# A change to a kernel

A Trainium2 kernel in Tile. Each change is traced through the code before it is run; then its result is given, and at the end why.

## The inputs

From the reference program:

~~~python
D_MODEL = 1024
BATCH = 1
SEQ = 1024
DEPTH = 1
HEAD_DIM = 64
HEADS_PER_GROUP = 8
DILATED_GROUPS = ((128, 1), (512, 4), (2048, 16))
N_GROUPS = len(DILATED_GROUPS)
N_ATTN_HEADS = N_GROUPS * HEADS_PER_GROUP
ATTN_W = N_ATTN_HEADS * HEAD_DIM
ATTN_OUT_W = HEADS_PER_GROUP * HEAD_DIM
BLOCK = 128
REL_BUCKETS = 32
REL_MAX_DISTANCE = 2048
CONV_CHANNELS = D_MODEL
CONV_WIDTH = 31
FFN_HIDDEN = -(-8 * D_MODEL // (3 * 256)) * 256
IN_W = 3 * ATTN_W + 2 * CONV_CHANNELS + 2 * D_MODEL
RMS_EPS = 1e-6
LN_EPS = 1e-5
NEG_INF = -1e30
kernel_name = "hybrid_dilated_attn_conformer_conv_gated_block"
_drawn_inputs = setup_inputs
def setup_inputs(seed: int = 0) -> dict:
    key = jax.random.key(seed)
    ks = jax.random.split(key, 20)
    f32 = jnp.float32
    def nrm(k, shape, scale):
        return jax.random.normal(k, shape, f32) * scale
    def gain(k, shape):
        return 1.0 + 0.05 * jax.random.normal(k, shape, f32)
    return {
        "x": jax.random.normal(ks[0], (BATCH, SEQ, D_MODEL), f32),
        "rel_bias_table": nrm(ks[1], (REL_BUCKETS, N_ATTN_HEADS), 0.2),
        "g_pre_mix": gain(ks[2], (DEPTH, D_MODEL)),
        "w_in": nrm(ks[3], (DEPTH, D_MODEL, IN_W), D_MODEL ** -0.5),
        "b_glu": nrm(ks[4], (DEPTH, 2 * CONV_CHANNELS), 0.02),
        "w_dw": nrm(ks[5], (DEPTH, CONV_WIDTH, CONV_CHANNELS), CONV_WIDTH ** -0.5),
        "b_dw": nrm(ks[6], (DEPTH, CONV_CHANNELS), 0.02),
        "g_conv_ln": gain(ks[7], (DEPTH, CONV_CHANNELS)),
        "b_conv_ln": nrm(ks[8], (DEPTH, CONV_CHANNELS), 0.02),
        "w_conv_out": nrm(ks[9], (DEPTH, CONV_CHANNELS, D_MODEL), CONV_CHANNELS ** -0.5),
        "b_conv_out": nrm(ks[10], (DEPTH, D_MODEL), 0.02),
        "w_attn_out": nrm(ks[11], (DEPTH, ATTN_OUT_W, D_MODEL), ATTN_OUT_W ** -0.5),
        "w_mix_out": nrm(ks[12], (DEPTH, D_MODEL, D_MODEL), D_MODEL ** -0.5),
        "g_post_mix": gain(ks[13], (DEPTH, D_MODEL)),
        "g_pre_ffn": gain(ks[14], (DEPTH, D_MODEL)),
        "w_ffn_in": nrm(ks[15], (DEPTH, D_MODEL, 2 * FFN_HIDDEN), D_MODEL ** -0.5),
        "w_ffn_out": nrm(ks[16], (DEPTH, FFN_HIDDEN, D_MODEL), FFN_HIDDEN ** -0.5),
        "g_post_ffn": gain(ks[17], (DEPTH, D_MODEL)),
    }
def setup_inputs(seed=0):
    import zlib
    import numpy as np
    out = dict(_drawn_inputs(seed))
    spreads = {}
    factors = {'b_glu': 3.046, 'b_conv_ln': 3.637}
    for name, (base, spread) in spreads.items():
        noise = np.random.default_rng([zlib.crc32(name.encode()), seed]).standard_normal(out[name].shape)
        drawn = base * np.exp(spread * noise) if base else spread * noise
        out[name] = __import__('jax').numpy.asarray(drawn.astype(out[name].dtype))
    for name, factor in factors.items():
        out[name] = (out[name] * factor).astype(out[name].dtype)
    return out
~~~

## The kernel

This version passes the check below. Parts that the changes do not touch are left out, as marked.

~~~python
from contextlib import ExitStack
from collections import deque
import math
import concourse.bass as bass
import concourse.tile as tile
from concourse import mybir
from concourse._compat import with_exitstack
F32 = mybir.dt.float32
# ... lines 9 to 14 stand in the diff
H = 512
FF = 2816
FT = FF // 128
TAPS = 31
DILS = (1, 4, 8)
SPAN = 128
NEG = -1e30
# ... lines 22 to 28 stand in the diff
PLAIN = 2
LAST = 5
NSLOT = 45
NHALF = 10
C_PRE, C_BU, C_BG, C_DW, C_BDW = 0, 8, 16, 24, 24 + 8 * TAPS
C_GLN = C_BDW + 8
C_BLN, C_BCO, C_POST, C_PREF, C_POSTF = (C_GLN + 8 * (i + 1) for i in range(5))
NPAR = C_POSTF + 8
def f(ap):
    return ap.bitcast(F32)
class Build:
    def __init__(self, ctx, tc, aps):
        self.tc, self.nc = tc, tc.nc
        self.__dict__.update(aps)
        self.small = ctx.enter_context(tc.tile_pool(name="small", bufs=1))
        self.pool = ctx.enter_context(tc.tile_pool(name="big", bufs=1))
        self.pctx = None
        self.dram = ctx.enter_context(tc.tile_pool(name="dr", bufs=1, space=bass.MemoryType.DRAM))
        ctx.enter_context(tc.manual_schedule())
        self.uid = 0
        self.gens = []
        self.raw, self.hl, self.pieces, self.plan = {}, {}, deque(), {}
        self.jobs, self.sent, self.queued = [], 0, 0
        self.wsplit = self.nc.vector
    def slot(self, dt=F32, shape=None):
        self.uid += 1
        return self.pool.tile(shape or [128, 1024], dt, tag="b", bufs=NSLOT, name=f"b{self.uid}")
    def half(self, dt=F32):
        self.uid += 1
        return self.pool.tile([128, 512], dt, tag="c", bufs=NHALF, name=f"c{self.uid}")
    def banks(self, **tags):
# ... lines 60 to 63 left out
        self.psum = self.pctx.enter_context(self.tc.tile_pool(
            name=f"ps{self.uid}", bufs=1, space=bass.MemoryType.PSUM, reuse_waits="tile"))
        self.tags = tags
    def bank(self, tag="g"):
        self.uid += 1
        return self.psum.tile([128, 512], F32, tag=tag, bufs=self.tags[tag], name=f"p{self.uid}")
# ... lines 70 to 72 left out
    def bg(self, g):
        e = [g, 0]
        self.gens.append(e)
        return e
    ticks = 0
    def tick(self):
# ... lines 79 to 83 left out
        for e in list(self.gens):
# ... lines 85 to 89 left out
            except StopIteration:
                self.gens.remove(e)
    fine, RATE, credit = None, RV, 0
    def beat(self):
# ... lines 94 to 96 left out
        while self.credit >= 1 and self.fine is not None:
# ... lines 98 to 100 left out
    def finish(self, e):
        if e in self.gens:
            for _ in e[0]:
                pass
            self.gens.remove(e)
# ... lines 106 to 108 left out
    def flush(self, i):
        while any(p[0] <= i for p in self.pieces):
            self.one_piece()
    def load_ahead(self, i):
        while self.sent < min(len(self.jobs), i + 1):
            j = self.sent
            src, n, _ = self.jobs[j]
            self.raw[j] = self.slot()
            self.nc.sync.dma_start(self.raw[j][:, :n], src)
            self.sent += 1
    def part(self, i, c):
        nc = self.nc
        n = self.jobs[i][1]
        s = slice(c * n // 2, (c + 1) * n // 2)
        if c == 0:
            self.hl[i] = (self.slot(F32R), self.slot(F32R))
        hi, lo = self.hl[i]
        r = self.raw[i]
        nc.scalar.copy(hi[:, s], r[:, s])
        (nc.vector if c == 0 else self.wsplit).tensor_tensor(lo[:, s], r[:, s], f(hi[:, s]), op=OP.subtract)
        if c == 1:
            del self.raw[i]
    def both(self, x):
        hi, lo = self.slot(F32R), self.slot(F32R)
        self.nc.scalar.copy(hi, x)
        self.wsplit.tensor_tensor(lo, x, f(hi), op=OP.subtract)
        return hi, lo
    def quarters(self, i, c):
# ... lines 137 to 142 left out
        add = self.wsplit.tensor_tensor
        l, r = slice(0, H), slice(H, 2 * H)
# ... lines 145 to 147 left out
        elif c == 1:
# ... lines 149 to 151 left out
        elif c == 2:
            h, w = self.both(self.s12)
            o["S1"], o["S2"] = (h[:, l], w[:, l]), (h[:, r], w[:, r])
        elif c == 3:
# ... lines 156 to 159 left out
        elif c == 4:
# ... lines 161 to 163 left out
        else:
            x = self.slot(F32R)
            nc.scalar.copy(x[:, l], a22)
            add(x[:, r], a22, f(x[:, l]), op=OP.subtract)
            o["A22"] = (x[:, l], x[:, r])
            del self.raw[i], self.raw[i - 1], self.hl[i]
    def queue_split(self, i):
        while self.queued < min(self.sent, i + 1):
            j = self.queued
            if self.jobs[j][2] == "row2":
                for c in range(3):
                    self.pieces.append((j, lambda j=j, c=c: self.quarters(j, c)))
            elif self.jobs[j][2] != "row1":
                for c in range(2):
                    self.pieces.append((j, lambda j=j, c=c: self.part(j, c)))
            self.queued += 1
    ahead = 0
    def weights(self, i):
        J = self.jobs
        def after(j):
            j += 1
            while j + 1 < len(J) and J[j + 1][2] in ("second", "row2"):
                j += 1
            return j
        j = after(i - 1) if i == 0 or J[i][2] not in ("second", "row2") else i
        j = after(j)
        j += self.ahead
        self.load_ahead(after(j))
# ... lines 192 to 194 left out
    def timed(self, now, then, load, split):
# ... lines 196 to 198 left out
        self.plan.setdefault(self.ticks + load, []).append(lambda: self.load_ahead(then[-1]))
        self.plan.setdefault(self.ticks + split, []).append(lambda: self.queue_split(then[-1]))
        return [self.hl.pop(i) for i in now]
    def pair(self, i):
# ... lines 203 to 208 left out
        if n < len(J) and J[n][2] == "row1":
            todo += [(LD, lambda: self.load_ahead(n + 1))]
            todo += [(k, lambda c=c: self.quarters(n + 1, c)) for c, k in enumerate(PC)]
            self.queued = n + 2
        elif n < len(J):
            todo += [(5, lambda: self.load_ahead(n + 1)), (20, lambda: self.queue_split(n + 1))]
        for k, s in todo:
            self.plan.setdefault(t + k, []).append(s)
        return self.hl[i]
    def unit(self, w, rhs, nk):
        nc = self.nc
        ps = self.bank()
        hi, lo = w
        for kt in range(nk):
            a, b = rhs(kt)
            s = slice(kt * 128, (kt + 1) * 128)
            nc.tensor.matmul(ps, hi[:, s], a, start=kt == 0, stop=False)
            self.beat()
            nc.tensor.matmul(ps, hi[:, s], b, start=False, stop=False)
            self.beat()
            nc.tensor.matmul(ps, lo[:, s], a, start=False, stop=kt == nk - 1)
# ... lines 230 to 232 left out
    def prod(self, ps, w, rhs, first, last):
        nc = self.nc
        hi, lo = w
        for kt in range(4):
            a, b = rhs[kt]
            s = slice(kt * 128, (kt + 1) * 128)
            nc.tensor.matmul(ps, hi[:, s], a, start=first and kt == 0, stop=False, skip_group_check=True)
            nc.tensor.matmul(ps, hi[:, s], b, start=False, stop=False, skip_group_check=True)
            nc.tensor.matmul(ps, lo[:, s], a, start=False, stop=kt == 3, skip_group_check=True)
            self.tick()
    def winograd(self, W, T, f11, f12, f21, f22):
        nc = self.nc
        X, Z = self.bank(), self.bank()
        x1, x2, v1 = self.half(), self.half(), self.half()
        self.prod(X, W["A11"], T["B11"], True, False)
        nc.scalar.copy(x1, X)
        self.prod(Z, W["A12"], T["B21"], True, True)
        rest = f11(Z, x1)
        Z = x1 = None
        self.prod(X, W["S2"], T["T2"], False, False)
        nc.scalar.copy(x2, X)
        V = self.bank()
        if rest:
            rest()
        self.prod(V, W["S1"], T["T1"], True, False)
        nc.scalar.copy(v1, V)
        self.prod(X, W["S3"], T["T3"], False, False)
        rest = f22(X, v1)
        v1 = None
        self.prod(V, W["S4"], T["B22"], False, True)
        if rest:
            rest()
        rest = f12(V, x2)
        V = x2 = None
        self.prod(X, W["A22"], T["T4"], False, True)
        if rest:
            rest()
        f21(X)
    def quarter_sums(self, B, blocks):
        nc = self.nc
        T = {n: [] for n in ("T1", "T2", "T3", "T4")}
        def keep(name, x):
            x = self.split(x, H)
            T[name].append((x[:, :H], x[:, H:]))
        last = None
        for i in range(4):
# ... lines 279 to 282 left out
            if last is not None:
                keep("T4", last)
                last = None
# ... lines 286 to 291 left out
            last = t1
# ... lines 293 to 296 left out
        last = None
        T["B11"], T["B21"], T["B22"] = blocks
        self.T = T
    def rstd(self, acc, n, eps_col):
        nc = self.nc
        nt = n // 128
        ps = self.bank("s")
# ... lines 304 to 306 left out
        st = self.tiny(8, "st", 2)
# ... lines 308 to 323 left out
    def consts(self):
# ... lines 325 to 327 left out
        self.ident = self.small.tile([128, 128], F32, name="ident")
# ... lines 329 to 343 left out
    def bias_lines(self):
        nc = self.nc
        self.rep = []
        def load(g):
            oh = self.slot()
            nc.sync.dma_start(oh[0:33, :384], self.p_onehot[g])
            return oh
        nxt = load(0)
        yield 10
        for g in range(3):
            oh, nxt = nxt, load(g + 1) if g < 2 else None
# ... lines 355 to 367 left out
    def bias_tile(self, g, hp):
        nc = self.nc
        bt = self.half()
        rep = self.rep[g]
        base = rep.offset + 2 * hp * 128 * 384
        nc.sync.dma_start(bt.rearrange("p (h c) -> p h c", h=2),
                          bass.AP(tensor=rep.tensor, offset=base + 127,
                                  ap=[[383, 128], [128 * 384, 2], [1, 256]]))
        return bt
    def start(self, jobs):
# ... lines 378 to 384 left out
        for hf in range(2):
# ... lines 386 to 391 left out
        for kt in range(2, KT):
# ... lines 393 to 395 left out
        self.hH, self.hL, acc = [], [], None
        for kt in range(KT):
            hi, lo = self.slot(F32R), self.slot(F32R)
# ... lines 399 to 412 left out
            self.hH.append(hi)
            self.hL.append(lo)
        for i in jobs:
            del self.raw[i]
        self.load_ahead(jobs[-1] + 2)
        self.queue_split(jobs[-1] + 2)
        norm = self.rstd(acc, T, self.eps_rms)
        pb = None
        for kt in range(KT):
            s = slice(kt * 128, (kt + 1) * 128)
            for i in range(n):
                for a, b in ((W[i][0], self.hH), (W[i][0], self.hL), (W[i][1], self.hH)):
                    for hf in range(2):
                        nc.tensor.matmul(banks[i][hf], a[:, s], b[kt][:, hf * H:(hf + 1) * H],
                                         start=kt == 0 and a is W[i][0] and b is self.hH,
                                         stop=kt == KT - 1 and a is W[i][1])
                self.tick()
            if kt == KT - 3:
                next(norm)
            if kt == KT - 2:
# ... lines 433 to 437 left out
        for hf in range(2):
            nc.scalar.copy(self.rs[:, hf * H:(hf + 1) * H], pb[hf])
        self.xs = xs
        return banks
    def renorm(self):
        nc = self.nc
        nh, nl = [], []
        for kt in range(KT + 1):
            if kt < KT:
                nh.append(self.slot(F32R))
                x = self.xs[kt]
                nc.vector.scalar_tensor_tensor(x, x, self.col(C_PRE + kt), self.rs, op0=OP.mult, op1=OP.mult)
                nc.scalar.copy(nh[kt], x)
                yield 1
            if kt:
                nl.append(self.slot(F32R))
                nc.vector.tensor_tensor(nl[-1], self.xs[kt - 1], f(nh[kt - 1]), op=OP.subtract)
                yield 2
        self.new = nh, nl
    def h_rhs(self, hf):
        s = slice(hf * H, (hf + 1) * H)
        return lambda kt: (self.hH[kt][:, s], self.hL[kt][:, s])
    def gate_out(self, j, sg, hf, ps, raw):
        nc = self.nc
        s = sg[:, hf * H:(hf + 1) * H]
        if raw:
            nc.vector.tensor_tensor(s, ps, self.rs[:, hf * H:(hf + 1) * H], op=OP.mult)
            ps = s
        nc.scalar.activation(s, ps, AF.Sigmoid, bias=self.col(C_BG + j))
    def glu_out(self, j, sg, hf, ps, raw):
        nc = self.nc
        s = sg[:, hf * H:(hf + 1) * H]
        if raw:
            t = self.half()
            nc.vector.tensor_tensor(t, ps, self.rs[:, hf * H:(hf + 1) * H], op=OP.mult)
            ps = t
        nc.vector.scalar_tensor_tensor(s, ps, self.col(C_BU + j), s, op0=OP.add, op1=OP.mult)
    def gate(self, j, job, raw=False):
        w = self.weights(job)
        sg = self.slot()
        for hf in range(2):
            self.gate_out(j, sg, hf, self.unit(w, self.h_rhs(hf), KT), raw)
        return sg
    def glu(self, j, job, sg, raw=False):
        w = self.weights(job)
        for hf in range(2):
            self.glu_out(j, sg, hf, self.unit(w, self.h_rhs(hf), KT), raw)
# ... lines 485 to 487 left out
    def conv_consts(self):
# ... lines 489 to 493 left out
        nc.vector.tensor_scalar(self.bias2, self.par[:, C_BDW:C_BDW + 8], 2.0, None, op0=OP.mult)
    def conv(self):
# ... lines 496 to 501 left out
        nxt = fetch(0)
        yield 0
        for b in range(8):
            while self.un <= b:
                yield 0
            u = nxt
# ... lines 508 to 510 left out
            nxt = None
            x = u.rearrange("p (m e) -> p e m", e=2)
            s = self.half()
            nc.vector.tensor_tensor(s, x[:, 0], x[:, 1], op=OP.add)
            src = (x[:, 0], x[:, 1], s)
            A = [self.bank("cv") for _ in range(3)]
            for j in range(16):
                if j == 8 and b < 7 and self.un > b + 1:
                    nxt = fetch(b + 1)
                w = (self.lag(b, 2 * j), self.lag(b, 2 * j + 1) if j < 15 else None,
                     self.pairs[:, b, j:j + 1] if j < 15 else self.lag(b, 30))
                for i in range(3):
                    if w[i] is None:
                        continue
                    if j == 0 and i == 1:
                        nc.vector.tensor_scalar(A[i], src[i], w[i], None, op0=OP.mult)
                    elif j == 0:
                        nc.vector.tensor_scalar(A[i], src[i], w[i], self.col(C_BDW + b) if i == 0 else
                                                self.bias2[:, b:b + 1], op0=OP.mult, op1=OP.add)
                    else:
                        nc.vector.scalar_tensor_tensor(A[i][:, j:], src[i][:, :H - j], w[i], A[i][:, j:],
                                                       op0=OP.mult, op1=OP.add)
                    yield self.conv_gap
            u = x = src = None
            o = self.slot()
            nc.scalar.copy(s, A[0])
            nc.scalar.copy(o[:, 0:1], A[0][:, 0:1])
# ... lines 538 to 540 left out
            nc.vector.tensor_tensor(o[:, H:], A[2], s, op=OP.subtract)
# ... lines 542 to 554 left out
    def half_out(self, dst, hf, x):
        self.nc.sync.dma_start(dst[:, hf * H:(hf + 1) * H], x)
    def glu_pair(self, j, job):
# ... lines 558 to 568 left out
        def f12(z, x):
            nc.vector.tensor_tensor(x, z, x, op=OP.add)
            def rest():
                sigmoid(x)
                nc.vector.scalar_tensor_tensor(x, s[1], -1.0, x, op0=OP.mult, op1=OP.mult)
# ... lines 574 to 576 left out
        def f21(x):
            u = self.half()
            nc.scalar.activation(u, x, AF.Identity, scale=-1.0, bias=self.col(C_BU + j))
            nc.vector.tensor_tensor(u, u, s[0], op=OP.mult)
            self.half_out(self.d_u[j], 0, u)
            self.un = j + 1
        self.winograd(self.pair(job), self.T, f11, f12, f21, f22)
    def gate_pair(self, dst, job):
        nc = self.nc
        def row1(hf):
            def g(z, x):
                nc.vector.tensor_tensor(x, z, x, op=OP.add)
                def rest():
                    nc.scalar.activation(x, x, AF.Sigmoid)
                    self.half_out(dst[0], hf, x)
                return rest
            return g
        def f22(x, v):
            nc.vector.tensor_tensor(v, x, v, op=OP.add)
            def rest():
                nc.scalar.activation(v, v, AF.Sigmoid, scale=-1.0)
                self.half_out(dst[1], 1, v)
            return rest
        def f21(x):
            o = self.half()
            nc.scalar.activation(o, x, AF.Sigmoid, scale=-1.0)
            self.half_out(dst[1], 0, o)
        self.winograd(self.pair(job), self.T, row1(0), row1(1), f21, f22)
    def qk_pair(self, g, hp, job):
        nc = self.nc
        dil = DILS[g]
        kh, kl, qh, ql = self.d_qk[g, hp]
        def perm(t):
            return t if dil == 1 else t.rearrange("p (c m) -> p m c", c=dil)
        def nat(t):
            return t if dil == 1 else t.rearrange("p (m c) -> p m c", c=dil)
        def out(dst, hf, t):
            if dil == 1:
                self.half_out(dst, hf, t)
            else:
                nc.sync.dma_start(dst.rearrange("p (c h m) -> p c h m", c=dil, h=2)[:, :, hf],
                                  t.rearrange("p (c m) -> p c m", c=dil))
        def parts(y, hf, dh, dl, scale):
            h = self.half(F32R)
            if scale is None:
                nc.scalar.copy(h, y)
                nc.vector.tensor_tensor(y.bitcast(F32R), y, f(h), op=OP.subtract)
            else:
                nc.scalar.activation(h, y, AF.Copy, scale=scale)
                nc.vector.scalar_tensor_tensor(y.bitcast(F32R), y, scale, f(h), op0=OP.mult, op1=OP.subtract)
            out(dh, hf, f(h))
            out(dl, hf, y)
        def row1(hf):
            def g(z, x):
                y = self.half()
                nc.vector.tensor_tensor(perm(y), nat(z), nat(x), op=OP.add)
                return lambda: parts(y, hf, kh, kl, None)
            return g
        def f22(x, v):
            y = self.half()
            nc.vector.tensor_tensor(perm(y), nat(x), nat(v), op=OP.add)
            return lambda: parts(y, 1, qh, ql, -0.125)
        def f21(x):
            h, l = self.half(F32R), self.half(F32R)
            nc.scalar.activation(perm(h), nat(x), AF.Copy, scale=-0.125)
            nc.vector.scalar_tensor_tensor(perm(l), nat(x), -0.125, perm(f(h)), op0=OP.mult, op1=OP.subtract)
            out(qh, 0, f(h))
            out(ql, 0, f(l))
        self.winograd(self.pair(job), self.T, row1(0), row1(1), f21, f22)
    def stacks(self, g, hp):
        nc = self.nc
        kh, kl, qh, ql = self.d_qk[g, hp]
# ... lines 649 to 693 stand in the diff
        order = [(g, hp) for g in range(3) for hp in range(4)]
        nxt, cur, u = self.stacks(*order.pop(0)), None, 8
# ... lines 696 to 723 stand in the diff
            blocks = [u - 1, u] if u % 2 else [u]
        else:
            blocks = [u]
        w0 = min(blocks[0], 6) if len(blocks) == 2 else (u // 2) * 2
# ... lines 728 to 738 stand in the diff
        st = p[5][:, u, :]
        nm = self.tiny(2, "nm", 4)
        for hh in range(2):
            nc.vector.tensor_tensor_reduce(sp[:, hh * 256:hh * 256 + n], ps[:, hh * 256 + d:hh * 256 + d + n],
                                           bt[:, hh * 256 + 256 - n:(hh + 1) * 256], 1.0, -3e38, OP.add, OP.max,
                                           st[:, hh:hh + 1])
        nc.vector.tensor_scalar(nm, st[:, 0:2], -1.0, None, op0=OP.mult)
        a.update(g=g, hp=hp, u=u, blocks=blocks, sp=sp, V=V, nm=nm, st=p[5], n=n)
    def att_e(self, a):
        nc = self.nc
        sp, n, u = a["sp"], a["n"], a["u"]
        for hh in range(2):
            nc.scalar.activation(sp[:, hh * 256:hh * 256 + n], sp[:, hh * 256:hh * 256 + n], AF.Exp,
                                 bias=a["nm"][:, hh:hh + 1], accum_out=a["st"][:, u, 2 + hh:3 + hh])
        if u == 7:
            self.tokens_out(a["g"], self.d_st[a["g"]][:, a["hp"], :], a["st"])
    def tokens_out(self, g, dst, src):
        if g == 0:
            d = dst.rearrange("(u p) e -> p u e", p=128)
            self.nc.sync.dma_start(d, src)
        elif g == 1:
            d = dst.rearrange("(b p c) e -> b p c e", b=2, c=4)
            for b in range(2):
                self.nc.sync.dma_start(d[b], src[:, b::2, :])
        else:
            d = dst.rearrange("(p u) e -> p u e", u=8)
            self.nc.sync.dma_start(d, src)
    def att_t(self, a):
        nc = self.nc
        nb = len(a["blocks"])
        ps = self.bank("t")
        for hh in range(2):
            for kb in range(nb):
# ... lines 772 to 804 stand in the diff
        sw = self.slot()
        st = sw[:, :384].rearrange("p (g t h e) -> p g t h e", g=3, t=8, h=4)
# ... lines 807 to 829 stand in the diff
        sc = self.slot()
        def v(i):
            return sc[:, i * 64:(i + 1) * 64].rearrange("p (t h e) -> p t h e", t=8, h=4)
        w = sc[:, 512:704].rearrange("p (t g h e) -> p g t h e", t=8, g=3, h=4)
        nc.vector.tensor_tensor(v(0), st[:, 0, :, :, 0:2], st[:, 1, :, :, 0:2], op=OP.max)
        nc.vector.tensor_tensor(v(0), v(0), st[:, 2, :, :, 0:2], op=OP.max)
        for g in range(3):
            nc.vector.tensor_tensor(v(1 + g), st[:, g, :, :, 0:2], v(0), op=OP.subtract)
        nc.scalar.activation(sc[:, 64:256], sc[:, 64:256], AF.Exp)
        yield 2
        for g in range(3):
            nc.vector.tensor_tensor(v(4 + g), st[:, g, :, :, 2:4], v(1 + g), op=OP.mult)
        nc.vector.tensor_tensor(v(4), v(4), v(5), op=OP.add)
        nc.vector.tensor_tensor(v(4), v(4), v(6), op=OP.add)
# ... lines 844 to 881 stand in the diff
        nc.scalar.copy(s[:, :n], src)
        nc.vector.tensor_tensor(s[:, 512:512 + n], src, f(s[:, :n]), op=OP.subtract)
        return s
    def rhs(self, ops):
        return lambda kt: (ops[kt][:, :512], ops[kt][:, 512:])
    def conv_norm(self):
        nc = self.nc
        ones = self.tiny(128, "ones", 1)
        nc.vector.memset(ones, 1.0 / D)
        mean = self.slot()
        A = []
        def load():
            A.append(self.slot())
            nc.sync.dma_start(A[-1], self.d_conv[len(A) - 1])
        for _ in range(4):
            load()
        yield 3
        for hf in range(2):
            s = slice(hf * H, (hf + 1) * H)
            ps = self.bank("s")
            nc.tensor.matmul(ps, ones, self.csum[:, s], start=True, stop=True)
            nc.scalar.copy(mean[:, s], ps)
# ... lines 904 to 906 left out
        for b in range(10):
            if b < 4:
                load()
            if b < 8:
                nc.vector.tensor_tensor(A[b], A[b], mean, op=OP.subtract)
            if 0 < b < 9:
                q.append(self.slot())
# ... lines 914 to 921 left out
        pb = yield from self.rstd(q[0], T, self.eps_ln)
        rs = self.slot()
        for hf in range(2):
            nc.scalar.copy(rs[:, hf * H:(hf + 1) * H], pb[hf])
        q = None
        for b in range(9):
            if b < 8:
                nc.vector.tensor_tensor(A[b], A[b], rs, op=OP.mult)
# ... lines 930 to 936 left out
    def conv_split(self):
        self.cop = [[], []]
        nc = self.nc
        def load(i):
            hf, b = divmod(i, 8)
            x = self.half()
            nc.sync.dma_start(x, self.d_act[b][:, hf * H:(hf + 1) * H])
            return x
        x = [load(i) for i in range(5)]
        yield 8
        for i in range(16):
            self.cop[i // 8].append(self.split(x.pop(0), H))
            if i < 11:
                x.append(load(i + 5))
            yield 1
            while i == 7 and self.hH is not None:
                yield 0
    def rstd_rows(self, m, e):
# ... lines 955 to 960 left out
        nc.vector.scalar_tensor_tensor(t, r, r, a, op0=OP.mult, op1=OP.mult)
        nc.vector.tensor_scalar(t, t, -0.5, 1.5, op0=OP.mult, op1=OP.add)
        nc.vector.tensor_tensor(r, r, t, op=OP.mult)
        return r
    def residual(self, banks, x, gain, out, gap=0):
# ... lines 966 to 973 left out
        for nh in range(2):
            s = slice(nh * H, (nh + 1) * H)
            nc.vector.scalar_tensor_tensor(out[:, s], banks[nh], r, gain[:, s], op0=OP.mult, op1=OP.mult)
            yield gap
        for nh in range(2):
            s = slice(nh * H, (nh + 1) * H)
            nc.vector.tensor_tensor(out[:, s], out[:, s], x[nh], op=OP.add)
            yield gap
    def mix_norm(self, tt, banks, x):
        nc = self.nc
        x2 = self.slot()
        yield from self.residual(banks, x, self.g_mix, x2)
# ... lines 986 to 992 left out
        self.hn[tt // 4].append(hn)
        if tt % 4 == 3:
            yield 12
            op, y = [], None
            for kt in range(8):
                ps = self.bank("s")
                for i in range(4):
                    nc.tensor.transpose(ps[:, i * 128:(i + 1) * 128], self.hn[tt // 4][i][:, kt * 128:(kt + 1) * 128], self.ident)
                if y is not None:
                    op.append(self.split(y, H))
# ... lines 1003 to 1006 left out
                self.h2f[tt // 4].append(y)
                yield 1
            op.append(self.split(y, H))
            self.h2[tt // 4] = op
            self.hn[tt // 4] = None
    def row_gain(self, src):
        g = self.slot()
        self.nc.sync.dma_start(g, bass.AP(tensor=src.tensor, offset=src.offset, ap=[[0, 128], [1, D]]))
        return g
def build(ctx, tc, aps):
    B = Build(ctx, tc, aps)
# ... lines 1018 to 1020 left out
    def job(src, n=1024, kind=""):
        J.append((src, n, kind))
# ... lines 1023 to 1027 left out
        return job(w_in[b], kind="row2")
    glu_jobs = [(job(w_in[NG + j]), job(w_in[NU + j])) for j in range(FIRST)]
    glu_pairs = [pair(NG + j, NU + j) for j in range(FIRST, 8)]
    ga = [pair(NGA + n, NGA + n + 1) for n in range(0, 8, 2)]
    gc = [pair(NGC + n, NGC + n + 1) for n in range(0, 8 - LATE, 2)]
    qkj = {(g, hp): pair(NK + 4 * g + hp, NQ + 4 * g + hp) for g in range(3) for hp in range(4)}
    vj = {(g, hg): (job(aps["w_v"][2 * g + hg, 0]), job(aps["w_v"][2 * g + hg, 1], kind="second"))
          for g in range(3) for hg in range(2)}
    late = [job(w_in[NGC + n]) for n in range(8 - LATE, 8)]
    co = [job(aps["w_co"][n]) for n in range(8)]
    ao = [job(aps["w_ao"][n], 512) for n in range(8)]
    mx = [job(aps["w_mx"][j]) for j in range(8)]
    fi = [(job(aps["w_fi"][j], kind="row1" if j >= PLAIN else ""),
           job(aps["w_fi"][FT + j], kind="row2" if j >= PLAIN else "")) for j in range(FT)]
    B.d_conv = [B.dram.tile([128, 1024], F32, name=f"dconv{b}") for b in range(8)]
    B.d_ga = [B.dram.tile([128, 1024], F32, name=f"dga{b}") for b in range(8)]
    B.d_act = [B.dram.tile([128, 1024], F32, name=f"dact{b}") for b in range(8)]
    B.d_u = [B.dram.tile([128, 1024], F32, name=f"du{b}") for b in range(8)]
    B.d_qk = {(g, hp): [B.dram.tile([128, 1024], F32, name=f"d{n}{g}{hp}") for n in ("kh", "kl", "qh", "ql")]
              for g in range(3) for hp in range(4)}
    B.d_gc = [B.dram.tile([128, 1024], F32, name=f"dgc{b}") for b in range(8)]
# ... lines 1049 to 1061 stand in the diff
    sgs = [B.slot(), B.slot()]
    for hf in range(2):
        B.gate_out(0, sgs[0], hf, banks[0][hf], True)
    for hf in range(2):
        B.glu_out(0, sgs[0], hf, banks[1][hf], True)
    u_out(0, sgs[0])
    for hf in range(2):
        B.gate_out(1, sgs[1], hf, banks[2][hf], True)
    banks = None
    B.banks(g=5, cv=3)
    rn = B.bg(B.renorm())
    bl = B.bg(B.bias_lines())
    u_out(1, B.glu(1, glu_jobs[1][1], sgs[1], True))
    sgs = None
    u_out(2, B.glu(2, glu_jobs[2][1], B.gate(2, glu_jobs[2][0], True), True))
    B.finish(rn)
    B.hH, B.hL = B.new
    xs = [[x[:, hf * H:(hf + 1) * H] for x in B.xs] for hf in range(2)]
    B.new = B.xs = B.rs = None
    h = [[(x[:, hf * H:(hf + 1) * H], y[:, hf * H:(hf + 1) * H]) for x, y in zip(B.hH, B.hL)] for hf in range(2)]
    qs = B.bg(B.quarter_sums(xs, (h[0][:4], h[0][4:], h[1][4:])))
    h = xs = None
    B.wsplit = nc.gpsimd
# ... lines 1085 to 1091 left out
    B.PIECE = 4
# ... lines 1093 to 1098 left out
    for g in range(3):
        for hp in range(4):
            B.qk_pair(g, hp, qkj[g, hp])
    B.T = None
    B.wsplit = nc.vector
    B.PIECE = 6
    B.finish(conv)
    assert bl not in B.gens
    B.banks(g=2, s=2, t=2, o=2)
    cn = B.bg(B.conv_norm())
    att = B.attention(cn)
    vs = list(vj.values()) + [late[:1] or co[:1]]
    for i, (g, hg) in enumerate(vj):
        if i == 1:
            next(att)
        B.v(g, hg, vs[i], vs[i + 1])
        if i == 1:
            B.fine = att
    assert cn not in B.gens
    cs = B.bg(B.conv_split())
    B.RATE = RU
    B.PIECE = 3
    for n in range(LATE):
        w = B.weights(late[n])
        s = B.slot()
        for hf in range(2):
            nc.scalar.copy(s[:, hf * H:(hf + 1) * H], B.unit(w, B.h_rhs(hf), KT))
        nc.sync.dma_start(B.d_gc[8 - LATE + n], s)
    w = s = None
    B.hH = B.hL = None
    B.OT = {}
    merge = None
    while len(B.cop[0]) < 8:
# ... lines 1132 to 1137 left out
    nxt = gate_load(B.d_gc[0])
    ws = {}
    for n, hf in [(0, 0), (1, 0), (0, 1), (1, 1)] + [(n, hf) for n in range(2, 8) for hf in range(2)]:
        if hf == 0:
            ws[n] = B.weights(co[n])
            mg.append(nxt)
            nxt = gate_load(B.d_gc[n + 1] if n < 7 else B.d_ga[0])
        while hf == 1 and len(B.cop[1]) < 8:
# ... lines 1146 to 1149 left out
        ps = B.unit(ws[n], B.rhs(B.cop[hf]), KT)
# ... lines 1151 to 1153 left out
        nc.vector.scalar_tensor_tensor(c, ps, B.col(C_BCO + n), c, op0=OP.add, op1=OP.mult)
        if hf:
            del ws[n]
    B.finish(cs)
    B.cop = None
# ... lines 1159 to 1162 left out
    B.PIECE = 1
    B.wsplit = nc.gpsimd
    for n in range(8):
        B.ahead = int(n >= 5)
        w = B.weights(ao[n])
        c, nxt = nxt, gate_load(B.d_ga[n + 1]) if n < 7 else None
        for hf in range(2):
            ps = B.unit(w, B.rhs(B.OT[hf]), 4)
            s = slice(hf * H, (hf + 1) * H)
            nc.vector.tensor_tensor(c[:, s], ps, c[:, s], op=OP.mult)
            nc.vector.tensor_tensor(c[:, s], c[:, s], mg[n][:, s], op=OP.add)
            x = B.slot(F32R)
            nc.scalar.copy(x[:, :H], c[:, s])
            mop[hf][n] = x
            rest()
            rest = lambda x=x, c=c[:, s]: nc.vector.tensor_tensor(x[:, H:], c, f(x[:, :H]), op=OP.subtract)
        mg[n] = None
    rest()
    B.OT = None
    W = [B.weights(mx[0])]
    B.g_mix = B.row_gain(aps["g_mix_row"])
    B.hn, B.h2, B.h2f = [[], []], [None, None], [[], []]
    norms = []
    def load_x(tt):
        x = (B.half(), B.half())
# ... lines 1188 to 1190 left out
    B.PIECE = 2
    xt = {0: load_x(0), 1: load_x(1)}
    for tiles in ((0, 1), (2,), (3,), (4,), (5,), (6,), (7,)):
        banks = {tt: (B.bank(), B.bank()) for tt in tiles}
        for kt in range(KT):
            if len(W) == kt:
                W.append(B.weights(mx[kt]))
            for tt in tiles:
                m = mop[tt // 4]
                o = (tt % 4) * 128
                for st, wt, a, b in ((m[kt][:, o:o + 128], W[kt][0], 1, 0), (m[kt][:, o:o + 128], W[kt][1], 0, 0),
                                     (m[kt][:, H + o:H + o + 128], W[kt][0], 0, 1)):
                    for nh in range(2):
                        nc.tensor.matmul(banks[tt][nh], st, wt[:, nh * H:(nh + 1) * H], start=bool(kt == 0 and a),
                                         stop=bool(kt == KT - 1 and b))
# ... lines 1206 to 1209 left out
        B.PIECE = 3
        B.ahead = 0
        m = None
        for tt in tiles:
# ... lines 1214 to 1219 left out
            norms.append(B.bg(B.mix_norm(tt, banks[tt], xt.pop(tt))))
    for e in norms[:-1]:
        B.finish(e)
    B.PIECE = 4
    held = {}
    def spill(p, name, x):
        nc.sync.dma_start(B.d_q[name][p], x)
    def sums(p, a11, a12, a21, a22):
        sub = nc.vector.tensor_tensor
        if a12 is None and a22 is None:
            s3 = B.half()
            sub(s3, a11, a21, op=OP.subtract)
            spill(p, "A11", a11)
            spill(p, "S3", s3)
        elif a12 is None:
# ... lines 1235 to 1237 left out
            sub(a11, a21, a11, op=OP.subtract)
            spill(p, "S2", a11)
        else:
            spill(p, "A12", a12)
            s4 = B.half()
            sub(s4, a12, a11, op=OP.subtract)
            spill(p, "S4", s4)
    def ffn_half(j, hf, W):
        o = B.half()
        ps = B.unit(W[0], B.rhs(B.h2[hf]), KT)
        nc.scalar.activation(o, ps, AF.Silu)
        ps = B.unit(W[1], B.rhs(B.h2[hf]), KT)
        nc.vector.tensor_tensor(o, ps, o, op=OP.mult)
        held[j, hf] = o
    B.wsplit = nc.vector
    Ws = []
    for j in range(PLAIN):
        Ws.append((B.weights(fi[j][0]), B.weights(fi[j][1])))
        ffn_half(j, 0, Ws[j])
    B.finish(norms[-1])
    B.g_mix = None
    h2 = [[(x[:, :H], x[:, H:]) for x in y] for y in B.h2]
    B.wsplit = nc.gpsimd
# ... lines 1261 to 1266 left out
    B.h2 = B.h2f = None
# ... lines 1268 to 1276 left out
    Wo, al, ws, T2, T3 = {}, {}, {}, {}, {}
    L, R = slice(0, H), slice(H, T)
    def w_load(p, r, c):
        if (p, r) not in Wo:
            Wo[p, r] = B.slot()
        s = (L, R)[c]
        nc.sync.dma_start(Wo[p, r][:, s], wo[2 * p + r][:, s])
    def a_load(k):
        if k < 7 * NP:
            x = B.half()
# ... lines 1287 to 1289 left out
    def loads(k):
# ... lines 1291 to 1293 left out
        while extra and (22 - len(extra)) * 30 <= 22 * (k - LEAD + 1):
            w_load(*extra.pop(0))
    def t2(p):
        if p // 2 not in T2:
            T2[p // 2] = B.slot()
        return T2[p // 2][:, (L, R)[p % 2]]
# ... lines 1300 to 1310 left out
        ws[k] = B.split(x, H)
# ... lines 1312 to 1367 left out
    B.T = None
    gain = B.row_gain(aps["g_ffn_row"])
    B.banks(g=8)
# ... lines 1371 to 1374 left out
        nc.scalar.activation(q, src, AF.Square, scale=ROOT, accum_out=SS[h][t][:, c:c + 1])
    def out_norm(h, t, last, gap):
        c, src = last
# ... lines 1378 to 1419 left out
    X, Y = [B.bank() for _ in range(4)], None
    for i in range(7):
        if i == 1 or i == 3:
            Y = [B.bank() for _ in range(4)]
# ... lines 1424 to 1468 left out
    while any(e in B.gens for e in bg):
# ... lines 1470 to 1479 left out
def kernel(**inputs):
# ... lines 1481 to 1493 left out
    dw = g["w_dw"][0][::-1].reshape(TAPS, 8, 128).transpose(2, 1, 0).reshape(128, 8 * TAPS)
# ... lines 1495 to 1501 left out
    for i, dil in enumerate(DILS):
# ... lines 1503 to 1533 left out
~~~

## The check

Each version is built for the chip and then run in the instruction-level simulator with its race detector on. The run must end, and the outputs must be finite and agree with the reference within bounds. A version can fail by a data race, a semaphore race, a deadlock, NaN or inf, wrong values, a read of memory that it has not written, or a refusal by the build. The simulator fills memory that was never written with NaN and refuses most reads of bytes that still belong to an earlier tile. Tile gives a tile its slot at its first write; tiles of one tag take their slots in the order in which the code first writes them, while other ready work may be reordered; a deadlock over slots is found when the kernel is built. The race detector takes semaphore waits and drains, with what follows from them, as order. Queue order serves between TensorE's matmuls and transposes, except in the row-tile case below; on another engine it does not order a compute instruction's write after an earlier compute instruction's read, whatever the distance. It also counts as data races, when nothing orders them, two engines on one PSUM bank and 32-partition quadrant, reads included; two matmuls from different row tiles of one tiling mode into one bank and quadrant; and two Pool instructions in which different Q7 cores both read or both write the same 16 partitions, the cores being counted from each operand's start partition. A wait on an engine's compute instruction covers its earlier compute instructions. Most reads of SBUF or PSUM bytes last written under another tensor's name are refused, padding included.

## Change 1, to the kernel above

~~~diff
--- before.py
+++ after.py
@@ -9,6 +9,7 @@
 F32R = mybir.dt.float32r
 AF = mybir.ActivationFunctionType
 OP = mybir.AluOpType
+AX = mybir.AxisListType
 T = 1024
 D = 1024
 KT = 8
@@ -22,7 +23,7 @@
 RMS_EPS = 1e-6
 ROOT = 1 / 32
 LN_EPS = 1e-5
-RV, RU = 1.2, 1.5
+RV, RU = 0.51, 0.98
 LD, PC = 7, (18, 20, 26)
 FIRST = 4
 LATE = 2
@@ -649,45 +650,60 @@
         Q, K = [], []
         for hh in range(2):
             r = slice(hh * 64, hh * 64 + 64)
-            k, l, q = self.slot(F32R), self.slot(F32R), self.slot(F32R)
-            for h, (x, y) in enumerate(((qh, q), (ql, q), (kh, k), (kh, k), (kl, l), (kl, l))):
-                nc.sync.dma_start(f(y[64 * (h % 2):64 * (h % 2) + 64]), x[r])
+            k, q = self.slot(F32R), self.slot(F32R)
+            for h in range(2):
+                d = slice(64 * h, 64 * h + 64)
+                nc.sync.dma_start(f(q[d]), (qh if h == hh else ql)[r])
+                nc.sync.dma_start(f(k[d]), kh[r])
             Q.append(q)
-            K.append((k, l))
-        return (g, hp, Q, K, self.bias_tile(g, hp),
+            K.append(k)
+        L = self.slot(F32R)
+        nc.sync.dma_start(f(L), kl)
+        return (g, hp, Q, (K, L), self.bias_tile(g, hp),
                 self.tiny(32, "stat", 3).rearrange("p (u e) -> p u e", u=8))
+    def values(self, g, hp):
+        V = []
+        src = self.d_v[g, hp // 2][:, (hp % 2) * 256:(hp % 2 + 1) * 256]
+        for i in range(2):
+            v = self.slot(F32R)
+            d = f(v).rearrange("p (u e) -> p u e", u=4)
+            if g == 0:
+                self.nc.sync.dma_start(d, src.rearrange("(u p) e -> p u e", p=128)[:, i * 4:i * 4 + 4])
+            elif g == 1:
+                for b in range(2):
+                    self.nc.sync.dma_start(d[:, b::2, :], src.rearrange("(b p c) e -> b p c e", b=2, c=4)[b][:, 2 * i:2 * i + 2])
+            else:
+                self.nc.sync.dma_start(d, src.rearrange("(p u) e -> p u e", u=8)[:, i * 4:i * 4 + 4])
+            V.append(v)
+        return V
     def v(self, g, hg, now, then):
         nc = self.nc
-        dil = DILS[g]
         W = self.timed(now, then, 6, 12)
-        out = (self.slot(), self.slot())
+        dst = self.d_v[g, hg].rearrange("(t p) e -> p t e", p=128)
         for i in range(0, 8, 2):
             ps = self.bank()
             for e in range(2):
+                t = slice((i + e) * 128, (i + e + 1) * 128)
+                o = ps[:, e * 256:(e + 1) * 256]
                 for kt in range(KT):
                     hi, lo = W[kt // 4]
                     s = slice((kt % 4) * 256, (kt % 4 + 1) * 256)
-                    st = []
-                    for a in (self.hH[kt], self.hL[kt]):
-                        if g == 0:
-                            st.append(a[:, (i + e) * 128:(i + e + 1) * 128])
-                        elif g == 1:
-                            c, b = divmod(i + e, 2)
-                            o = c + b * 512
-                            st.append(a[:, o:o + 4 * 127 + 1:4])
-                        else:
-                            st.append(a[:, i + e:i + e + 8 * 127 + 1:8])
-                    o = ps[:, e * 256:(e + 1) * 256]
-                    nc.tensor.matmul(o, st[0], hi[:, s], start=kt == 0, stop=False)
+                    a, b = self.hH[kt][:, t], self.hL[kt][:, t]
+                    nc.tensor.matmul(o, a, hi[:, s], start=kt == 0, stop=False)
                     self.beat()
-                    nc.tensor.matmul(o, st[0], lo[:, s], start=False, stop=False)
+                    nc.tensor.matmul(o, a, lo[:, s], start=False, stop=False)
                     self.beat()
-                    nc.tensor.matmul(o, st[1], hi[:, s], start=False, stop=kt == KT - 1)
+                    nc.tensor.matmul(o, b, hi[:, s], start=False, stop=kt == KT - 1)
                     self.beat()
                     if kt % 2:
                         self.tick()
-            nc.scalar.copy(out[i // 4][:, (i % 4) * 256:(i % 4 + 2) * 256], ps)
-        self.V[g, hg] = out
+            x = self.slot(F32R)
+            v = x.rearrange("p (t e c) -> p t e c", t=8, e=2)
+            y = ps.rearrange("p (t c) -> p t c", t=8)
+            nc.scalar.copy(v[:, :, 0], y)
+            nc.vector.tensor_tensor(v[:, :, 1], y, f(v[:, :, 0]), op=OP.subtract)
+            nc.sync.dma_start(dst[:, i:i + 2], f(x).rearrange("p (t e) -> p t e", t=2))
+        self.vn += 1
     LT, LP = 3, 4
     def attention(self, after):
         live, s, total = {}, 0, 96
@@ -696,28 +712,29 @@
         while s < total + self.LP:
             if s < total:
                 if u == 8:
-                    while (nxt[0], nxt[1] // 2) not in self.V or after in self.gens:
+                    while nxt[0] * 2 + nxt[1] // 2 >= self.vn or after in self.gens:
                         yield 0
-                    V = self.V[nxt[0], nxt[1] // 2]
-                    if nxt[1] % 2:
-                        del self.V[nxt[0], nxt[1] // 2]
+                    V = self.values(nxt[0], nxt[1])
                     cur, u, nxt = nxt, 0, None
                 live[s] = a = {}
                 yield from self.att_s(a, cur, V, u)
                 u += 1
-                if u == 3 and order:
+                if u == 8:
+                    cur = V = None
+                if u == 4 and order:
                     nxt = self.stacks(*order.pop(0))
             if 0 <= s - 1 < total:
                 self.att_e(live[s - 1])
             yield 0
             if 0 <= s - self.LT < total:
-                yield from self.att_t(live[s - self.LT])
+                self.att_t(live[s - self.LT])
+                yield 0
             if 0 <= s - self.LP < total:
                 yield from self.att_p(live.pop(s - self.LP))
             s += 1
     def att_s(self, a, p, V, u):
         nc = self.nc
-        g, hp, Q, K, bt, _ = p
+        g, hp, Q, (K, L), bt, _ = p
         if g == 0:
             blocks = [u - 1, u] if u else [u]
         elif g == 1:
@@ -728,11 +745,12 @@
         d = (blocks[0] - w0) * 128
         n = 128 * len(blocks)
         ps = self.bank("s")
-        for hh in range(2):
-            q, k = slice(u * 128, (u + 1) * 128), slice(w0 * 128, w0 * 128 + 256)
-            o = ps[:, hh * 256:(hh + 1) * 256]
-            for i in range(2):
-                nc.tensor.matmul(o, Q[hh][:, q], K[hh][i][:, k], start=i == 0, stop=i == 1)
+        q, k = slice(u * 128, (u + 1) * 128), slice(w0 * 128, w0 * 128 + 256)
+        for i in range(2):
+            for hh in range(2):
+                r = slice(hh * 64, hh * 64 + 64) if i else slice(0, 128)
+                nc.tensor.matmul(ps[:, hh * 256:(hh + 1) * 256], Q[hh][r, q], (L if i else K[hh])[r, k],
+                                 start=i == 0, stop=i == 1, skip_group_check=True)
                 if hh + i < 2:
                     yield 0
         sp = self.half()
@@ -772,33 +790,34 @@
                 i = hh * nb + kb
                 nc.tensor.transpose(ps[:, i * 128:(i + 1) * 128],
                                     a["sp"][:, hh * 256 + kb * 128:hh * 256 + (kb + 1) * 128], self.ident)
-                yield 0
-        pt = self.half()
-        nc.scalar.copy(pt[:, :2 * nb * 128], ps[:, :2 * nb * 128])
-        a["pt"] = pt
+        a["sp"] = None
+        n = 2 * nb * 128
+        hi, lo = self.half(F32R), self.half(F32R)
+        nc.scalar.copy(hi[:, :n], ps[:, :n])
+        nc.vector.tensor_tensor(lo[:, :n], ps[:, :n], f(hi[:, :n]), op=OP.subtract)
+        a["pt"] = hi, lo
     def att_p(self, a):
         nc = self.nc
         g, hp, u, nb = a["g"], a["hp"], a["u"], len(a["blocks"])
         ps = self.bank("o")
-        for i, kb in enumerate(a["blocks"]):
-            for hh in range(2):
-                c = (kb % 4) * 256 + (hp % 2) * 128 + hh * 64
-                nc.tensor.matmul(ps[hh * 64:(hh + 1) * 64, 0:128], a["V"][kb // 4][:, c:c + 64],
-                                 a["pt"][:, (hh * nb + i) * 128:(hh * nb + i + 1) * 128],
-                                 start=i == 0, stop=i == nb - 1, skip_group_check=True)
+        hi, lo = a["pt"]
+        for hh in range(2):
+            o = hh * 128
+            for i, kb in enumerate(a["blocks"]):
+                c = (kb % 4) * 256 + hh * 128
+                v = a["V"][kb // 4]
+                s = slice((hh * nb + i) * 128, (hh * nb + i + 1) * 128)
+                nc.tensor.matmul(ps[:, o:o + 128], hi[:, s], v[:, c:c + 128], start=i == 0, stop=False,
+                                 skip_group_check=True)
+                nc.tensor.matmul(ps[:, o:o + 64], lo[:, s], v[:, c:c + 64], start=False, stop=i == nb - 1,
+                                 skip_group_check=True)
                 yield 0
         if u == 0:
             self.O = self.slot()
-        if g == 0:
-            d = self.O[:, u * 128:(u + 1) * 128]
-        elif g == 1:
-            c, b = divmod(u, 2)
-            d = self.O[:, c + b * 512:c + b * 512 + 4 * 127 + 1:4]
-        else:
-            d = self.O[:, u:u + 8 * 127 + 1:8]
-        nc.vector.tensor_copy(d, ps[:, 0:128])
+        nc.vector.tensor_reduce(self.O[:, u * 128:(u + 1) * 128].rearrange("p (h c) -> p h c", h=2),
+                                ps[:, :256].rearrange("p (h e c) -> p h c e", h=2, e=2), AX.X, OP.add)
         if u == 7:
-            nc.sync.dma_start(self.d_att[g, hp], self.O)
+            self.tokens_out(g, self.d_att[g][:, hp * 128:(hp + 1) * 128], self.O.rearrange("p (u e) -> p u e", u=8))
             self.O = None
     def merge(self):
         nc = self.nc
@@ -807,23 +826,11 @@
         for g in range(3):
             for tt in range(8):
                 nc.sync.dma_start(st[:, g, tt], self.d_st[g][tt * 128:(tt + 1) * 128])
-        def load(i):
-            hp, hf = divmod(i, 2)
+        def load(t):
             r = []
             for g in range(3):
-                t = self.half()
-                nc.sync.dma_start(t, self.d_att[g, hp][:, hf * H:(hf + 1) * H])
-                r.append(t)
-            return r
-        def spread(hp):
-            r = []
-            for g in range(3):
-                t = self.slot()
-                for hh in range(2):
-                    nc.sync.dma_start(t[hh * 64:(hh + 1) * 64], bass.AP(
-                        tensor=self.d_w.tensor, offset=self.d_w.offset + (g * 8 + hp * 2 + hh) * T,
-                        ap=[[0, 64], [1, T]]))
-                r.append(t)
+                r.append(self.half())
+                nc.sync.dma_start(r[g], self.d_att[g][t * 128:(t + 1) * 128, :])
             return r
         nxt = load(0)
         yield 20
@@ -844,38 +851,32 @@
         nc.vector.reciprocal(v(5), v(4))
         for g in range(3):
             nc.vector.tensor_tensor(w[:, g], v(1 + g), v(5), op=OP.mult)
-        yield 8
+        sw = None
+        yield 2
+        self.OT = {0: [], 1: []}
         for hf in range(2):
-            ps = self.bank("s")
+            m = []
             for i in range(4):
                 t = hf * 4 + i
-                nc.tensor.transpose(ps[0:24, i * 128:(i + 1) * 128], sc[:, 512 + t * 24:536 + t * 24], self.ident)
-            nc.scalar.copy(sw[0:24, hf * H:(hf + 1) * H], ps[0:24])
-        nc.sync.dma_start(self.d_w, sw[0:24])
-        sc = sw = None
-        ws = spread(0)
-        yield 8
-        self.OT = {0: [], 1: []}
-        last = None
-        for i in range(8):
-            hp, hf = divmod(i, 2)
-            r = nxt
-            if i < 7:
-                nxt = load(i + 1)
-            for g in range(3):
-                nc.vector.tensor_tensor(r[g], r[g], ws[g][:, hf * H:(hf + 1) * H], op=OP.mult)
+                r = nxt
+                nxt = load(t + 1) if t < 7 else None
+                for g in range(3):
+                    a = sc[:, 512 + t * 24 + g * 8:512 + t * 24 + g * 8 + 8].unsqueeze(2).to_broadcast([128, 8, 64])
+                    y = r[g].rearrange("p (h c) -> p h c", h=8)
+                    nc.vector.tensor_tensor(y, y, a, op=OP.mult)
+                    if g:
+                        nc.vector.tensor_tensor(r[0], r[0], r[g], op=OP.add)
+                        r[g] = None
+                    yield 1
+                m.append(r[0])
+                r = y = None
+            for hp in range(4):
+                ps = self.bank("s")
+                for i in range(4):
+                    nc.tensor.transpose(ps[:, i * 128:(i + 1) * 128], m[i][:, hp * 128:(hp + 1) * 128], self.ident)
+                self.OT[hf].append(self.split(ps, H))
                 yield 1
-            if last:
-                self.OT[last[0]].append(self.split(last[1], H))
-                yield 1
-            if hf and hp < 3:
-                ws = spread(hp + 1)
-            nc.vector.tensor_tensor(r[0], r[0], r[1], op=OP.add)
-            yield 0
-            nc.vector.tensor_tensor(r[0], r[0], r[2], op=OP.add)
-            last = hf, r[0]
-            yield 1
-        self.OT[1].append(self.split(r[0], H))
+            m = None
     def split(self, src, n):
         nc = self.nc
         s = self.slot(F32R)
@@ -1049,13 +1050,13 @@
     B.d_x2 = [B.dram.tile([128, 1024], F32, name=f"dx2{t}") for t in range(8)]
     B.d_q = {n: [B.dram.tile([128, H], F32, name=f"dq{n}_{p}") for p in range(FT // 2)]
              for n in ("A11", "A12", "A22", "S1", "S2", "S3", "S4")}
-    B.d_att = {(g, hp): B.dram.tile([128, T], F32, name=f"datt{g}{hp}") for g in range(3) for hp in range(4)}
-    B.d_w = B.dram.tile([24, T], F32, name="dw")
+    B.d_att = [B.dram.tile([T, H], F32, name=f"datt{g}") for g in range(3)]
+    B.d_v = {(g, hg): B.dram.tile([T, 512], F32, name=f"dv{g}{hg}") for g in range(3) for hg in range(2)}
     B.d_st = [B.dram.tile([1024, 4, 4], F32, name=f"dst{g}") for g in range(3)]
     def u_out(j, x):
         nc.sync.dma_start(B.d_u[j], x)
         B.un = j + 1
-    B.V, B.un = {}, 0
+    B.vn, B.un = 0, 0
     j0 = (glu_jobs[0][0], glu_jobs[0][1], glu_jobs[1][0])
     B.banks(g=6, s=2)
     banks = B.start(j0)
~~~

### Trace

1. The diff in order.
 - Adds `AX`. `RV, RU` fall from 1.2, 1.5 to 0.51, 0.98, which changes the pace of `beat`.
 - `stacks`: per head one k and one q slot (tag "b"). One shared `L` slot takes `kl` whole.
 - `values` (new): two "b" slots per head pair, DMAed from `d_v`.
 - `v`: stationary operand in natural token order; result split hi/lo into a slot and stored to `d_v`; `vn` counts finished groups.
 - `attention`: gate on `vn`, `stacks` at u == 4, `cur = V = None` at u == 8, `att_t` is a plain call.
 - `att_s`: loops swapped to i outer and hh inner; i = 1 uses 64 partitions per head; `skip_group_check=True`; bank "s".
 - `att_t`: hi/lo halves (tag "c"). `att_p`: output [query, 2x128] in bank "o", then a reduce. Output goes through `tokens_out` to `d_att`.
 - `merge`: per-token weights, transposes in bank "s". DRAM tiles change; `B.V` becomes `B.vn`.

2. `stacks`. For hh = 0, q rows 0-63 get `qh` and rows 64-127 get `ql`; for hh = 1, rows 0-63 get `ql` and rows 64-127 get `qh`. k holds `kh[r]` in both halves. So the full product is kh·qh + kh·ql. `L` keeps head hh at rows hh*64, and Q[hh][hh*64:...] is `qh` for both heads, so kl·qh pairs the right rows. All bytes are written before use. The operands hold what the three-term product needs.

3. `v`. Bank [128, 512] holds two token tiles of 256. `x` is viewed as t=8, e=2, c=64, which is 1024 elements; `ps` as t=8, c=64, which is 512. Tile i takes 512 columns: 4 heads of hi 64, lo 64. The e = 0 group ends (kt = 7, `stop`) before e = 1 starts, so that start clears bits nobody needs again. VectorE reads one PSUM input and one SBUF input, which is legal. `dst[:, i:i + 2]` has two tiles of 512, matching `x`. The first trip stores tiles 0,1, a middle one 4,5, the last 6,7.

4. `values` and the gate. For (g, hp) the group is g*2 + hp//2, and the wait ends only once it is below `vn` and `after` has left `gens`. (0,0) needs vn of 1; (2,3), group 5, needs 6, reached after the sixth call. `src` takes 256 columns for two heads, and `(kb % 4) * 256 + hh * 128` picks hi at 0-63 and lo at 64-127. For g = 1, block u = 2c + b: slot i holds c = 2i and 2i+1, and `d[:, b::2]` puts b where u%2 = b. The indices agree.

5. `att_s`, the groups. Write the trips out:
 - i=0, hh=0: rows 0-127, columns 0-255, start=True.
 - i=0, hh=1: rows 0-127, columns 256-511, start=True.
 - i=1, hh=0: rows 0-63, columns 0-255, start=False.
 - i=1, hh=1: rows 64-127, columns 256-511, start=False.
 Does the second start harm the first group? The Trainium skill's PSUM page says a `first_mm` matmul clears the bits of the whole 2 KiB bank in the quadrants it writes, and that a group still open there then overwrites instead of adding. Both starts write 128 partitions of one bank. So the third matmul finds clear bits on columns 0-255 and replaces kh·(qh+ql) with kl·qh, a rounding residue. Every even head loses its scores, in all 96 units. The before version ran hh outer, so group 0 was complete before group 1 started. `skip_group_check=True` takes away a group check that might have spoken. The result is finite but wrong on any schedule.

6. `att_s`, the row tiles. The third and fourth matmuls contract 64 partitions, starting at 0 and at 64: two row tiles of one 64-row mode. Both write all 128 output partitions of the same bank; disjoint columns do not help. The PSUM page says different row tiles may not access one bank at the same time and that software must synchronise them. What orders this pair? Only `yield 0` and the queue. Neither reads what the other wrote, and both are TensorE instructions, for which queue order is given rather than a semaphore. The check excludes queue order across row tiles and lists exactly this pair as a race.

7. Could work in between order them? Rates 0.51 and 0.98 are below 1, so in the `beat` phases a full-array matmul of `v` or `unit` usually falls between the two. That is a queue neighbour writing another bank; it supplies no semaphore wait or drain between the pair. If a change of tiling mode were counted as order, this race would vanish in those phases and step 5 would decide. The drive lines in the later `while` loops are left out.

8. `att_t`. Transposes fill 2*nb*128 columns, at most 512, one bank. ScalarE copies, then VectorE subtracts and waits for `hi`, so the two readers of the bank are ordered. Halves at `att_s(s)`: sp 4, hi/lo of s-4 2, bias 2, so 8 of 10; during `att_t`, 3 + 4 + 2 = 9. `conv_split` adds 5, over 10, but `split` of its tiles and `att_p` are independent work that frees slots. Whether the build can take that work first is not shown.

9. `att_p`. hh outer, i inner: each group ends before the next start. For hi, 128 columns; lo then adds into the first 64, whose bits are set. The reduce sums e = 0 and e = 1 over 256 columns, giving p·v hi, p·v lo and the lo·hi term. VectorE reads PSUM and writes SBUF, legal.

10. `merge`. Weights sit at 512 + t*24 + g*8 + head, with (t g h e) giving 3*4*2 = 24 per tile. `d_att[g]` is [1024, 512], loaded as [128, 512] halves. Transposes of m[0..3] at hp*128 fill one bank, then `split` reads it with ScalarE and VectorE, the second dependent on the first. OT[hf] gets 4 entries, which `unit(..., 4)` needs.

11. Weighing. Two faults sit in the same four matmuls. The race of step 6 is met in the first units, while the simulator runs with its detector; the wrong values of step 5 are certain but show only when outputs are compared. A slot deadlock at build is possible but not established. The forecast is failure, first as a data race across row tiles in bank "s", with wrong values as the next likeliest result.

Verdict before the run: it fails with a data race (chance of passing: 4 in 100).

### Result

The version deadlocked.

~~~text
DeadlockException: Deadlock detected!
Tile c1194_7685 (needed by I-7687, InstTensorTensor from kernel.py::797) is waiting for a slot of tag 'c' of pool 'big' (bufs=10); all of that tag's slots are held by c1091_7175, c1163_7567, c1175_7624, c1181_7645, c1182_7647, c1183_7649, c1184_7651, c1185_7653, c1190_7673, c1193_7684.
If the tiles on a line above must be live at the same time, raise bufs= for their tag or give some of them another tag.
  line 1531, in kernel: with tile.TileContext(nc) as tc:
~~~

## Trying a fix

The `lo` of `att_t` (c1194, line 797) finds all ten "c" slots held. c1181 to c1185, with DMA-spaced numbers, are the five loads of `conv_split`; c1193 is `hi`. c1091, c1163, c1175 and c1190 are likely bias and score tiles. Step 8 left this open. In program order attention alone peaks at nine: three `sp`, two bias tiles, the pair of unit s-4, the pair of s-3. The change set it off by making `pt` a pair. One slot remains, so `conv_split` may hold one half. `NHALF` would need unshown SBUF space. Steps 5 and 6 stand behind it: the second start clears the first head's bits, and two row tiles meet in one bank. Heads must go in turn, over all 128 rows.

~~~diff
--- before.py
+++ after.py
@@ -747,9 +747,8 @@
         ps = self.bank("s")
         q, k = slice(u * 128, (u + 1) * 128), slice(w0 * 128, w0 * 128 + 256)
-        for i in range(2):
-            for hh in range(2):
-                r = slice(hh * 64, hh * 64 + 64) if i else slice(0, 128)
-                nc.tensor.matmul(ps[:, hh * 256:(hh + 1) * 256], Q[hh][r, q], (L if i else K[hh])[r, k],
-                                 start=i == 0, stop=i == 1, skip_group_check=True)
+        for hh in range(2):
+            for i in range(2):
+                nc.tensor.matmul(ps[:, hh * 256:(hh + 1) * 256], Q[hh][:, q], (L if i else K[hh])[:, k],
+                                 start=i == 0, stop=i == 1)
                 if hh + i < 2:
                     yield 0
@@ -944,10 +943,10 @@
             nc.sync.dma_start(x, self.d_act[b][:, hf * H:(hf + 1) * H])
             return x
-        x = [load(i) for i in range(5)]
+        x = [load(0)]
         yield 8
         for i in range(16):
             self.cop[i // 8].append(self.split(x.pop(0), H))
-            if i < 11:
-                x.append(load(i + 5))
+            if i < 15:
+                x.append(load(i + 1))
             yield 1
             while i == 7 and self.hH is not None:
~~~

Nine halves plus one fit in ten even without reordering, and `merge` also peaks at nine. Each head's sum now ends before the next start, with no row tiles. The shared `L` adds the other head's low key times low query, a product of two residues, as small as the dropped term. The risk left is tag "b": attention now likely overlaps the `co` loop, near 44 of 45 slots, with left-out lines uncounted. Chance of passing: 62 in 100.

The patched version passed the check.

The run confirms that tag "c" now fits and that the outputs agree; on a chip the patched version was not run. The patch cures the deadlock. It gives up `conv_split`'s load-ahead and the half-height product, so `L` adds a residue of the other head; running `att_p` before `att_t` would also lower the peak in program order, though likely not cure this deadlock alone, since no older pair seems to be among the holders. "Heads must go in turn, over all 128 rows" is too strong in both halves: with `start` on the bank's first matmul alone the heads may alternate, since the second head's first matmul then finds clear bits and overwrites, and a semaphore wait between the row tiles would also order them. The `att_s` hunk, not run alone, is unproven.

## Why change 1 failed

The deciding rule comes from the check's text: tiles of one tag are first written in code order, and a deadlock over slots is found when the kernel is built. Under `tc.manual_schedule()` each engine here issues in code order, so the VectorE subtract of a `split` that stands behind `yield 8` is queued behind the waiting `lo` and cannot come in time to free its tile. Before the change `att_t` took one half per unit, and that likely left the last slot for it. That the pair alone set the deadlock off was not run: the rates and the place of `stacks` changed too.

On a chip. The build stops while the instructions are being ordered, so no program exists and nothing reaches a chip.

The trace in hindsight. Step 8 had the count and let it go because "`split` of its tiles and `att_p` are independent work that frees slots". It added that whether the build can take that work first is not shown, and went no further. No older `hi`, `lo` pair seems to be among the holders, so `att_p` likely did free its pair, and that was not enough.

Step 11 then ranked a run-time race above a build failure, which is met first.

Steps 5 and 6 remain unrefuted: by the Trainium skill's PSUM page, the second start clears the first group's bits in that bank, and different row tiles must not write one bank at once. Neither was run here. The patched version has neither fault: it puts `hh` outside and `i` inside, and uses all 128 rows of `Q[hh]`, `K[hh]` and `L`.

To carry over. When a change splits one tile into two under a tag with a fixed `bufs`, recount every generator that holds that tag at once. Credit a release only if the instruction that frees it is not queued behind the one that waits.
